# A change to a kernel

A Trainium2 kernel in raw Bass. Each change is traced through the code before it is run; then its result is given, and at the end why.

## The inputs

From the reference program:

~~~python
D_MODEL = 2048
BATCH = 1
SEQ = 256
DEPTH = 1
GRID_W = 64
CTX_LEN = 256
N_MIXERS = 3
N_MOD = 6
MLP_HIDDEN = 4 * D_MODEL
NORM_EPS = 1e-6
FNET_GROUPS = 8
FNET_GROUP_DIM = D_MODEL // FNET_GROUPS
HGRN_EXPAND = 128
HGRN_HEADS = D_MODEL // HGRN_EXPAND
HGRN_DK = HGRN_EXPAND
HGRN_DV = D_MODEL // HGRN_HEADS
HGRN_F = HGRN_HEADS * HGRN_DK
HGRN_CHUNK = 16
DIFF_HEAD_DIM = 128
DIFF_HEADS = D_MODEL // (2 * DIFF_HEAD_DIM)
DIFF_V_DIM = 2 * DIFF_HEAD_DIM
Q_BLOCK = 128
ROPE_BASE = 10000.0
F32 = jnp.float32
HEAD_DIM = 128
D_MIX = D_MODEL
GLA_HEADS = D_MIX // 2 // HEAD_DIM
GLA_DK = HEAD_DIM // 2
GLA_DV = HEAD_DIM
GLA_RANK = 16
GLA_TAU = 16.0
GLA_CHUNK = 64
FOX_HEADS = D_MIX // 4 // HEAD_DIM
FOX_BLOCK = 128
MEM_HEADS = 4
MEM_TOKENS = 256
N_OUT_HEADS = GLA_HEADS + FOX_HEADS + MEM_HEADS
D_FF = 4 * D_MODEL
EPS = 1e-6
_drawn_inputs = setup_inputs
def setup_inputs(seed=0):
    out = dict(first_inputs(seed))
    for name, value in second_inputs(seed + 1).items():
        if name != "x":
            out[name + "_2"] = value
    return out
def setup_inputs(seed=0):
    import zlib
    import numpy as np
    out = dict(_drawn_inputs(seed))
    spreads = {}
    factors = {'b_mod': 3.461,
     'attn_norm_g_2': 3.87,
     'fox_q_norm_g_2': 8.0,
     'fox_k_norm_g_2': 8.0,
     'mem_norm_g_2': 8.0,
     'mem_q_norm_g_2': 8.0,
     'mem_k_norm_g_2': 8.0,
     'out_norm_g_2': 6.7,
     'mlp_norm_g_2': 12.086}
    for name, (base, spread) in spreads.items():
        noise = np.random.default_rng([zlib.crc32(name.encode()), seed]).standard_normal(out[name].shape)
        drawn = base * np.exp(spread * noise) if base else spread * noise
        out[name] = __import__('jax').numpy.asarray(drawn.astype(out[name].dtype))
    for name, factor in factors.items():
        out[name] = (out[name] * factor).astype(out[name].dtype)
    return out
~~~

## The kernel

This version passes the check below. Parts that the changes do not touch are left out, as marked.

~~~python
from contextlib import ExitStack
import concourse.bass as bass
import numpy as np
from concourse import mybir
F32 = mybir.dt.float32
F32R = mybir.dt.float32r
U8 = mybir.dt.uint8
ALU = mybir.AluOpType
ACT = mybir.ActivationFunctionType
AX = mybir.AxisListType
P = 128
D = 2048
S = 256
HALVES = S // P
KT = D // P
# ... lines 16 to 18 left out
RAW = 8
FIRST = 12
QT = FF // D
GQ = D // GC
MODC = 1024
MODN = KT * D // MODC
QUAD = 4
QP = P // QUAD
SC1_QUADS = tuple(n for n in range(32) if n // QUAD not in (3, 7))
G1_QUADS = tuple(n for n in range(32) if n // QUAD not in (1, 7))
# ... lines 29 to 36 stand in the diff
PE_MOD = dict(sc1=SC1_QUADS, sh1=SH1_QUADS, g1=G1_QUADS, sh2=SH2_QUADS)
EPS = 1e-6
NEG = -1e30
# ... lines 40 to 44 left out
def program(nc, x, c, w_mod, b_mod, norm_g, w_mlp_in, w_mlp_out, fnet_w_out, mem, attn_g, w_in, gla_w2, gla_b,
# ... lines 46 to 48 left out
    with ctx:
        sems = {}
        def sem(name):
            if name not in sems:
                sems[name] = ctx.enter_context(nc.semaphore(name))
            return sems[name]
        BASE = 16512
        KB = 1024
        O_WH, O_RAW = 0, 32 * KB
        O_H, O_XT, O_U, O_Y = 80 * KB, 96 * KB, 128 * KB, 160 * KB
# ... lines 59 to 70 left out
        raw_y = at("raw_y", [P, 4, MODC], F32, O_Y)
# ... lines 72 to 79 left out
        acc = [at(f"acc{i}", [P, D], F32, o) for i, o in enumerate((O_ACC0, O_ACC1))]
# ... lines 81 to 108 left out
        pt = at("pt", [P, 4, 2, S], F32, O_H)
# ... lines 110 to 121 left out
        bias = at("bias", [P, 8, S], F32, O_RAW + RAW * 4 * KB + 8 * KB)
# ... lines 123 to 137 left out
        mx, nmx, sm, rs = (const(n, [P, 8], F32) for n in ("mx", "nmx", "sm", "rs"))
        factor = {n: const("factor_" + n, [P, 8], F32) for n in HEAD_NORMS}
        ps = ctx.enter_context(nc.psum_tensor("ps", [P, 8, 512], F32))
# ... lines 141 to 158 left out
        G_MEM, G_FN, G_ML1 = 0, 2, 2 + GQ
# ... lines 160 to 199 left out
        USES = [[cc for cc in range(C_ML1) if SLOT_AT[cc] == s] for s in range(FIRST + 6)]
# ... lines 201 to 215 left out
        def row_loads(engine, part):
# ... lines 217 to 222 left out
            for dst, src in rows_of[part::2]:
                engine.dma_start(dst, src).then_inc(sem(f"rows_in{part}"), 16)
        block = ctx.enter_context(nc.Block())
        @block.sync
        def _(sp):
            def load(cc, view):
                s, use = slot_of(cc)
                before = USES[s][use - 2] if use > 1 else None
                if before in CHUNK_AT:
                    sp.wait_ge(sem("chunk_used"), CHUNK_AT[before] + 1)
                elif before is not None:
                    sp.wait_ge(*mod_used(before))
# ... lines 235 to 276 left out
                    sp.wait_ge(sem("chunk_used"), m0 + (i - RAW + 1))
# ... lines 278 to 309 left out
                sp.wait_ge(sem("evacuated"), G_ML2 + 2 * QT * GQ - GQ + g + 1)
# ... lines 311 to 313 left out
            sp.wait_ge(sem("evacuated"), G_ML2 + 2 * QT * GQ)
# ... lines 315 to 317 left out
        def _(pool):
            pool.memset(ones[:, :], 1.0).then_inc(sem("const_set"), 1)
            pool.memset(eps[:, :], EPS).then_inc(sem("const_set"), 1)
            def seed(n, a, vec):
                t = (acc[0], acc[1], acc2)[a]
                pool.memset(t[:, :], 0.0).then_inc(sem("acc_zero"), 1)
                pool.wait_ge(sem("acc_zero"), n)
                pool.dma_start(t[0:1, :], b_mod[0:1, vec * D:(vec + 1) * D]).then_inc(sem(f"acc{a}_seeded"), 16)
            def side_gain(k, row, half):
                pool.dma_start(slot[:, :], norm_g[0, row:row + 1, half * MODC:(half + 1) * MODC]
                               .to_broadcast([P, MODC])).then_inc(sem("slot_in"), 16)
# ... lines 329 to 335 left out
            pool.wait_ge(sem("evacuated"), 2)
# ... lines 337 to 344 left out
            pool.wait_ge(sem("evacuated"), G_ML1)
            seed(6, 0, 5)
            def side_tile(n2, half):
                if half == 0:
                    pool.wait_ge(sem("slot_used"), n2 * 2 + 2)
                else:
                    pool.wait_ge(sem("slot_used"), n2 * 2 + 3)
# ... lines 352 to 362 stand in the diff
                    pool.wait_ge(sem("turn_in"), 16 * k)
                pool.dma_start(scratch[half].rearrange("(j n) -> j n", n=GC),
                               src[0:2 * QP:QP, half * MODC:half * MODC + GC]).then_inc(sem("turn_out"), 16)
                pool.wait_ge(sem("turn_out"), 16 * (k + 1))
                pool.dma_start(dst[:, half * CH:(half + 1) * CH], scratch[half].rearrange("(c p) -> p c", p=P),
                               allow_slow_non_contiguous=True).then_inc(sem("turn_in"), 16)
            def shift_row(half):
                turned_row(half, s2, acc2, s2_dram, half)
            def bias_row(pair):
# ... lines 372 to 391 stand in the diff
            pool.memset(wsr[:, :, :], 0.0).then_inc(sem("wsr_zero"), 1)
            pool.wait_ge(sem("wsr_zero"), 1)
# ... lines 394 to 424 left out
        def _(pe):
            mm = nc.tensor.matmul
            def T_chunk(G, i, wide, s, split, beside=None, bank=None, at=None):
# ... lines 428 to 430 left out
                def high(t, j):
                    kt = 2 * i + t
                    mm(ps[:, 4 * par + j, :], wh[:, at, t, j * P:(j + 1) * P], flat(xt[:, kt, :, :]), start=kt == 0, stop=kt == KT - 1,
                       skip_group_check=True)
# ... lines 435 to 444 left out
                    last.then_inc(sem("chunk_used"), 1)
                    return
                for t in range(2):
                    kt = 2 * i + t
                    first, end = kt == 0, kt == KT - 1
# ... lines 450 to 457 left out
                last.then_inc(sem("chunk_used"), 1)
# ... lines 459 to 470 left out
                last.then_inc(sem("chunk_used"), 1)
            def bank_free(G):
                if not isinstance(G, int) or G >= 2:
                    pe.wait_ge(sem("evacuated"), G - 1)
            def transposes(build, src, rounds=range(4), drained=None):
# ... lines 476 to 509 left out
            def sum_pair(a, bank, pairs=range(KT // 2)):
                def pair(n):
# ... lines 512 to 515 left out
            def mod_sum(a, bank, halves=(0, 1), kts=None, end=True):
                for kt in kts or range(8 * halves[0], 8 * halves[-1] + 8):
                    last = mm(ps[:, bank, kt:kt + 1], (acc[0], acc[1], acc2)[a][:, kt * P:(kt + 1) * P], ones[:, 0:1], start=True, stop=True,
                              skip_group_check=True)
# ... lines 520 to 583 left out
                    pe.wait_ge(sem("evacuated"), 1)
# ... lines 585 to 613 left out
            pe.wait_ge(sem("evacuated"), 2)
# ... lines 615 to 641 left out
            pe.wait_ge(sem("evacuated"), G_ML1 - 1)
            mod_rows("sh2", C_SH2, 0, 2)
            pe.wait_ge(sem("evacuated"), G_ML1)
# ... lines 645 to 654 left out
                    pe.wait_ge(sem("evacuated"), G_ML1 + 1)
# ... lines 656 to 658 left out
                    pe.wait_ge(sem("evacuated"), G_ML1 + 3)
# ... lines 660 to 665 left out
            def again_sum(pair):
                pe.wait_ge(sem("again_used"), KT * (pair + 1))
                row_sum(acc[1], pair, 2 + pair)
            def mlp(G0, build, ups, between=None):
                def down(s, n, p, e, after=None):
                    pe.wait_ge(sem("evacuated"), s * 4 + p * 2 + (G0 + e - 1))
# ... lines 672 to 679 left out
                    pe.wait_ge(sem("evacuated"), G - 1)
# ... lines 681 to 691 left out
                                done.then_inc(sem("chunk_used"), 1)
# ... lines 693 to 700 left out
                    pe.wait_ge(sem("evacuated"), s * 4 + p * 2 + (G0 + e - 1))
# ... lines 702 to 707 left out
                def first_ready(g):
                    def step(i):
                        if g == 0 and i in (0, 1, 2, 4, 6):
                            pe.wait_ge(sem("x1_lo"), i + 1 if i < 2 else i // 2 + 2)
                        if g in (2, 4) and i == 0:
                            pe.wait_ge(sem("turn_rows"), g // 2)
                        if g == 4 and i % 2 == 0:
                            pe.wait_ge(sem("xt_ready"), 4 + 1 + i // 2)
                    return step
# ... lines 717 to 719 left out
                def quarter(q):
                    with pe.Fori(0, 2) as p:
                        for e in range(2):
                            up(q * 2, p, e)
                    with pe.Fori(0, 2) as p:
                        for e in range(2):
                            down(q * 2 + 1, q, p, e)
                def last_quarter(q):
                    with pe.Fori(0, 2) as p:
# ... lines 729 to 734 left out
                            else:
                                down(q * 2 + 1, q, p, e)
                def with_again(g):
# ... lines 738 to 744 stand in the diff
                    for g in range(2 * GQ):
                        up(g // 4, g % 4 // 2, g % 2, first_ready(g), lambda i: first_beside(g, i))
                    for g in range(GQ):
                        down(2, 0, g // 2, g % 2, with_again(g))
                    with pe.Fori(0, 2) as p:
# ... lines 750 to 752 left out
                else:
                    for g in range(GQ):
                        up(0, g // 2, g % 2, built if g == 0 else None, out_rest if g == 0 else None)
                    with pe.Fori(0, 2) as p:
                        for e in range(2):
                            down(1, 0, p, e)
                    with pe.Fori(1, QT - 1) as q:
# ... lines 760 to 775 left out
            pe.wait_ge(sem("evacuated"), G_WIN - 1)
# ... lines 777 to 798 left out
            def att_level(n):
# ... lines 800 to 806 left out
                for hd in range(8):
                    o64 = 64 * (hd % 2)
                    for tb in range(1 if n == 0 else HALVES):
                        if 0 < n and not diag:
                            later = qd[o64:o64 + 64, hd // 2, tb * P:(tb + 1) * P].rearrange("p (n two m) -> p n two m", two=2, m=m)[:, :, 1, :]
                            at0 = (8 * (hd % 2) + 2 * (hd // 2) + tb) * (P // 2)
                            last = mm(ps[:, 4 + at0 // 512, at0 % 512:at0 % 512 + P // 2].rearrange("p (n m) -> p n m", m=m),
                                      kd[o64:o64 + 64, hd // 2, tb * P:(tb + 1) * P], later, start=True, stop=True)
                            continue
                        col = (4 * (hd % 2) + hd // 2 if n == 0 else 8 * (hd % 2) + 2 * (hd // 2) + tb) * P
                        i0 = P if n == 0 else tb * P
                        last = mm(ps[:, 4 + col // 512, col % 512:col % 512 + P],
                                  ka[o64:o64 + 64, hd // 2, tb * P:(tb + 1) * P],
                                  qa[o64:o64 + 64, hd // 2, i0:i0 + P], start=True, stop=True)
                last.then_inc(sem("lvl_mm"), 1)
            def att_gla_out():
                pe.wait_ge(sem("lvl_out"), len(LEVELS))
                for hd in range(8):
                    o0, o1 = (ps[:, 4 + 2 * (hd // 4) + a, (hd % 4) * P:(hd % 4 + 1) * P] for a in range(HALVES))
                    v0, v1 = (gv[:, a, hd * P:(hd + 1) * P] for a in range(2))
                    at0, off = 8 * (hd % 2) + 2 * (hd // 2), (4 * (hd % 2) + hd // 2) * P
                    mm(o0, sd[:, at0, :], v0, start=hd % 4 == 0, stop=True, skip_group_check=True)
                    mm(o1, flat(soff[:, :, :])[:, off:off + P], v0, start=hd % 4 == 0, stop=False, skip_group_check=True)
                    last = mm(o1, sd[:, at0 + 1, :], v1, start=False, stop=True, skip_group_check=True)
                last.then_inc(sem("gla_mm"), 1)
            def head_turn(src, bank):
                for hd in range(4):
                    for half in range(HALVES):
                        last = nc.tensor.transpose(ps[:, bank + hd // 2, (hd % 2) * S + half * P:(hd % 2) * S + (half + 1) * P],
                                                   src[:, half, hd * P:(hd + 1) * P], ident[:, :])
                return last
            def att_tok_turn(name, k, bank):
                pe.wait_ge(sem("evacuated"), G_WIN + k + 1)
                head_turn(tok, bank).then_inc(sem("tok_turn"), 1)
# ... lines 841 to 857 stand in the diff
            def att_pv(name, val):
# ... lines 859 to 867 stand in the diff
                G = G_WIN + k
                bank_free(G)
# ... lines 870 to 923 left out
                pe.wait_ge(sem("evacuated"), G_WO + g + 1)
# ... lines 925 to 933 left out
                pe.wait_ge(sem("evacuated"), G_WO + g - 1 if g < GQ - 1 else G_WO)
# ... lines 935 to 950 left out
        def _(act):
# ... lines 952 to 957 left out
            for dst, src in consts:
                act.dma_start(dst, src).then_inc(sem("consts_in"), 16)
# ... lines 960 to 962 left out
                    act.wait_ge(sem("chunk_used"), used)
# ... lines 964 to 973 left out
            def root(n):
                act.wait_ge(sem("ssm_ready"), n)
                A(srt[:, :], ssm[:, :], ACT.Sqrt, bias=eps[:, 0:1], scale=1.0 / D).then_inc(sem("rooted"), 1)
            def xt_hi(build, gain, rounds=range(4)):
                for r in rounds:
                    act.wait_ge(sem("turned"), 4 * build + r + 1)
                    for j in range(4):
                        src = ps[:, turn_bank(build, r) + j // 2, (j % 2) * S:(j % 2 + 1) * S]
# ... lines 982 to 985 left out
            A(vtmp[:, :], v("c", KT), ACT.Exp, scale=-1.0).then_inc(sem("c_exp"), 1)
# ... lines 987 to 1022 left out
            act.wait_ge(sem("chunk_used"), CH)
            A(flat(mksq[:, :, :]).rearrange("p (b n) -> p b n", b=2), ps[:, 0:2, :], ACT.Square).then_inc(sem("mksq_ready"), 1)
            A(flat(mkt[:, :, :]).rearrange("p (b n) -> p b n", b=2), ps[:, 0:2, :], ACT.Copy).then_inc(sem("evacuated"), 1)
            for m in range(CH + 4, 2 * CH):
                hi_static(m)
                if m == 2 * CH - 3:
# ... lines 1029 to 1032 left out
                    A(mksq[:, :, :], mksq[:, :, :], ACT.Exp, scale=-0.5).then_inc(sem("mk_root"), 1)
            act.wait_ge(sem("chunk_used"), 2 * CH)
            A(mvt[:, :, :], ps[:, 2:4, :], ACT.Copy).then_inc(sem("evacuated"), 1)
# ... lines 1036 to 1072 left out
                act.wait_ge(sem("chunk_used"), CH * (G_FN + g + 1))
# ... lines 1074 to 1108 left out
                act.wait_ge(sem("chunk_used"), CH * G_ML1 + (28, 28, 30, 32)[r])
# ... lines 1110 to 1128 left out
            def out_hi(g):
                def step(j):
                    if j == 1:
                        act.wait_ge(sem("turned"), 12 + g + 1)
                        for n in range(4):
                            kt = 4 * g + n
                            last = A(xt[:, kt, 0, :], ps[:, 6 + n // 2, (n % 2) * S:(n % 2 + 1) * S], ACT.Copy,
                                     scale=v("mlp", 1, kt))
                        last.then_inc(sem("xt_hi"), 1)
                return step
            def mlp_up(G0, s, n, p, e, copied, between=None):
                hi_run(s * 32 + p * 16 + (CH * (G0 + e) + 4), between)
                act.wait_ge(sem("chunk_used"), s * 32 + p * 16 + CH * (G0 + e + 1))
                b0 = 4 * ((G0 + e) % 2)
                A(tmp[:, :, :], ps[:, b0:b0 + 4, S:2 * S], ACT.Copy).then_inc(sem("up_lo"), 1)
                act.wait_ge(sem("up_sq"), n * 4 + p * 2 + (copied + e + 1))
                A(u[:, bass.ds(p * 8 + 4 * e, 4), 0, :], tmp[:, :, :], ACT.Copy).then_inc(sem("u_hi"), 1)
            def mlp_down(G0, s, p, e, squared, final=False, between=None):
                m0 = s * 32 + p * 16 + (CH * (G0 + e) + 4)
                if final:
                    for j in range(4):
                        hi(4 + j, (4 + j, (m0 + (CH * (FIRST_USES[4 + j] - G_ML1) + 4)) * 2), m0 + (j - CH + 1))
                else:
                    hi_run(m0, between)
                if squared and not final:
                    act.wait_ge(sem("evacuated"), s * 4 + p * 2 + (G0 + e + 1))
                    for a in range(HALVES):
                        A(tmp[:, 2 * a:2 * a + 2, :].rearrange("p a b -> p (a b)"),
                          y[:, a, bass.ds(p * 1024 + e * GC, GC)], ACT.Square,
                          accum_out=ssq[:, a, bass.ds(p * 2 + e, 1)]).then_inc(sem("ysq"), 1)
# ... lines 1159 to 1170 left out
            def summed_row(k, t, half, bank):
                act.wait_ge(sem("turn_mm"), k + 1)
                A(t[0:2 * QP, half * MODC:half * MODC + GC], ps[0:2 * QP, bank, :], ACT.Copy).then_inc(sem("turn_rows"), 1)
            def held_bias(g):
                act.wait_ge(sem("turn_in"), 16 * (g // 2 + 3))
                for b in range(4):
                    last = A(zp[:, g, b, :], zp[:, g, b, :], ACT.Identity, bias=hb[:, 4 * g + b:4 * g + b + 1])
                last.then_inc(sem("held_biased"), 1)
            def held_hi(g):
                act.wait_ge(sem("up_sq"), GQ + g + 1)
                act.wait_ge(sem("chunk_used"), CH * (G_ML1 + 2 * GQ + 3) + 2 * g + 2)
                A(u[:, 4 * g:4 * g + 4, 0, :], zp[:, g, :, :], ACT.Copy).then_inc(sem("u_hi"), 1)
            def mlp1_first():
                for g in range(GQ):
                    for j in range(CH):
# ... lines 1186 to 1188 left out
                        if (g, j) in ((1, 7), (3, 7)):
                            summed_row(g // 2, acc2, g // 2, 0)
                        if (g, j) in ((3, 5), (3, 6)):
                            shifted_hi(j - 5)
                    act.wait_ge(sem("chunk_used"), CH * (G_ML1 + g + 1))
# ... lines 1194 to 1196 left out
                    if j < 2:
                        shifted_hi(2 + j)
                for g in range(GQ):
# ... lines 1200 to 1222 stand in the diff
            def last_squares(a):
                if a == 0:
                    act.wait_ge(sem("half_out"), 1)
                else:
                    act.wait_ge(sem("evacuated"), G_WIN)
# ... lines 1228 to 1257 left out
            def lvl_exp(n):
                act.wait_ge(sem("lvl_d"), n + 1)
                A(eg[:, :, :], eg[:, :, :], ACT.Exp, scale=1.0 / GLA_TAU).then_inc(sem("lvl_e"), 1)
            def head_factor(name, ready, value, bank, scale_of):
                act.wait_ge(sem(ready), value)
                squares = head_sq[name in ("fo", "mo")]
                for n in range(8):
                    half, hd = divmod(n, 4)
                    by = scale_of(half, hd)
                    src = ps[:, bank + half, hd * P:(hd + 1) * P]
# ... lines 1268 to 1274 left out
                A(factor[name][:, :], factor[name][:, :], ACT.Ln, bias=eps[:, 0:1], scale=1.0 / P).then_inc(sem("head_ln"), 1)
                act.wait_ge(sem("head_ln"), n)
                A(factor[name][:, :], factor[name][:, :], ACT.Exp, scale=-0.5).then_inc(sem("head_root"), 1)
            def token_factor(name, k):
                head_factor(name, "chunk_used", CH * (G_WIN + k + 1), 2 * ((G_WIN + k) % 2), lambda half, hd: rstd[:, half:half + 1])
            def soft_factor(name, done):
                act.wait_ge(sem(done + "_rs"), 1)
                head_factor(name, done + "_pv", 1, 4, lambda half, hd: rs[:, 2 * hd + half:2 * hd + half + 1])
            def head_in(name, dst, bank, gain):
                act.wait_ge(sem("tok_turn"), HEAD_INS.index(name) + 1)
                A(flat(dst[:, :, :]).rearrange("p (b n) -> p b n", b=2), ps[:, bank:bank + 2, :], ACT.Copy,
# ... lines 1286 to 1292 left out
            def forget_logs(j):
                if j == 2:
                    act.wait_ge(sem("z_neg"), 2)
                    for t in (eg[:, :, :], fft[32:36, :]):
                        A(t, t, ACT.Exp).then_inc(sem("z_exp"), 1)
                    act.wait_ge(sem("z_exp"), 2)
                    for t in (eg[:, :, :], fft[32:36, :]):
                        A(t, t, ACT.Ln, bias=1.0).then_inc(sem("z_ln"), 1)
# ... lines 1301 to 1307 stand in the diff
                A(gt[:, :, :], zt[:, :, :], ACT.Abs).then_inc(sem("gate_abs"), 1)
                act.wait_ge(sem("gate_abs"), k - 7)
                A(gt[:, :, :], gt[:, :, :], ACT.Exp, scale=-1.0).then_inc(sem("gate_e"), 1)
            def gate_steps(k):
                n = k - 7
                def step(j):
                    if j == 1 and k < 11:
                        gate_exp(k)
                    if j == (2 if k < 11 else 0):
                        act.wait_ge(sem("gate_e"), n)
                        A(gt[:, :, :], gt[:, :, :], ACT.Ln, bias=1.0).then_inc(sem("gate_ln"), 1)
                    if j == (3 if k < 11 else 1):
                        act.wait_ge(sem("gate_log"), n)
                        A(gt[:, :, :], gt[:, :, :], ACT.Exp).then_inc(sem("gate_s"), 1)
                    if (j, k) == (4, 11):
                        gate_hi(3)
                return step
# ... lines 1325 to 1364 left out
                act.wait_ge(sem("evacuated"), G_WO + g + 1)
# ... lines 1366 to 1377 left out
        def _(dve):
            V = nc.vector
            steps = [0]
            def link(ins):
                steps[0] += 1
                ins.then_inc(sem("dve_step"), 1)
                dve.wait_ge(sem("dve_step"), steps[0])
# ... lines 1385 to 1396 left out
            def gemv(vec, c0, n, a):
# ... lines 1398 to 1406 left out
                V.scalar_tensor_tensor(out=t, in0=tile_at(s), scalar=siluc[:, kt:kt + 1], in1=t,
                                       op0=ALU.mult, op1=ALU.add).then_inc(mod_used(mod_c(c0, n))[0], 1)
            folds = [0]
            def fold(vec, c0, half, a, bank):
# ... lines 1411 to 1414 left out
                V.scalar_tensor_tensor(out=t, in0=ps[:, bank:bank + 2, :], scalar=1.0 / QP, in1=t,
                                       op0=ALU.mult, op1=ALU.add).then_inc(sem("rows_folded"), 1)
                folds[0] += 1
                summed[vec, half] = (sem("rows_folded"), folds[0])
            def mean(parts, n, done, value, half=slice(0, HALVES), meanwhile=None):
                dve.wait_ge(sem(done), value)
                V.tensor_reduce(ssm[:, half], ssq[:, half, 0:parts], AX.X, ALU.add).then_inc(sem("ssm_ready"), 1)
# ... lines 1422 to 1437 left out
            def mod_vector(n, dst, bank):
                dve.wait_ge(sem("mod_mm"), n)
                V.tensor_copy(dst, ps[:, bank, 0:KT]).then_inc(sem("mod_out"), 1)
# ... lines 1441 to 1483 left out
                    dve.wait_ge(sem("evacuated"), 1)
# ... lines 1485 to 1558 left out
                last.then_inc(sem("evacuated"), 1)
# ... lines 1560 to 1572 left out
            def residual(n):
                a, b = divmod(n, 2)
                cols = slice(b * 1024, (b + 1) * 1024)
                V.scalar_tensor_tensor(out=h[:, a, cols], in0=y[:, a, cols], scalar=rstd[:, a:a + 1],
                                       in1=h[:, a, cols], op0=ALU.mult, op1=ALU.add).then_inc(sem("h_piece"), 1)
# ... lines 1578 to 1588 left out
            dve.wait_ge(sem("evacuated"), G_ML1)
# ... lines 1590 to 1618 left out
            def side_chunk(s, p, e):
# ... lines 1620 to 1623 left out
                V.scalar_tensor_tensor(out=t, in0=slot[:, :], scalar=siluc[:, bass.ds(s * 2 + p, 1)], in1=t,
                                       op0=ALU.mult, op1=ALU.add).then_inc(sem("slot_used"), 1)
            def side_tile(n):
                dve.wait_ge(sem("slot_in"), n * 16 + 48)
                dve.wait_ge(sem("slot_used"), n + 1)
                t = acc[0][:, n % 2 * MODC:(n % 2 + 1) * MODC]
                V.scalar_tensor_tensor(out=t, in0=slot[:, :], scalar=siluc[:, n // 2:n // 2 + 1], in1=t,
                                       op0=ALU.mult, op1=ALU.add).then_inc(sem("slot_used"), 1)
            def mlp_up(G0, s, n, p, e, copied, halved, side, between=None):
                lo_run(s * 32 + p * 16 + (CH * (G0 + e) + 4), between)
                if side is True:
                    side_chunk(s, p, e)
                elif side is not False:
                    side_tile(side)
                b0 = 4 * ((G0 + e) % 2)
                dve.wait_ge(sem("up_lo"), s * 2 + p * 2 + (halved + e + 1))
                V.tensor_tensor(tmp[:, :, :], ps[:, b0:b0 + 4, 0:S], tmp[:, :, :], ALU.add).then_inc(sem("evacuated"), 1)
                dve.wait_ge(sem("evacuated"), s * 4 + p * 2 + (G0 + e + 1))
                V.scalar_tensor_tensor(out=tmp[:, :, :], in0=tmp[:, :, :], scalar=0.0, in1=tmp[:, :, :],
                                       op0=ALU.max, op1=ALU.mult).then_inc(sem("up_sq"), 1)
                dve.wait_ge(sem("u_hi"), n * 4 + p * 2 + (copied + e + 1))
                w = bass.ds(p * 8 + 4 * e, 4)
                V.tensor_tensor(u[:, w, 1, :], tmp[:, :, :], u[:, w, 0, :].bitcast(F32),
                                ALU.subtract).then_inc(sem("u_lo"), 1)
            def mlp_down(G0, s, p, e, side, onto, first=False, last=False, tail=False, between=None, sides=()):
                m0 = s * 32 + p * 16 + (CH * (G0 + e) + 4)
                early = side and last and p == 1
                if early and e == 0:
                    side_chunk(s, 1, 0)
                if tail and not side:
                    for j in range(4):
                        lo(4 + j, 4 + j, m0 + (j + 1))
                elif tail:
                    for j in range(4):
                        if j == 2:
                            gate(1, (2, 6), 2 + MODN, (0,))
                        lo(4 + j, 4 + j, m0 + (j + 1))
                    return
                else:
                    lo_run(m0, between)
                if early and e == 0:
                    side_chunk(s, 1, 1)
                elif sides:
                    for n in sides:
                        side_tile(n)
                elif side and not early:
                    side_chunk(s, p, e)
                b0 = 4 * ((G0 + e) % 2)
                if tail:
                    for a in range(HALVES):
                        if a == 0:
                            dve.wait_ge(sem("half_mm"), 2)
                        else:
                            dve.wait_ge(sem("chunk_used"), CH * (G_ML2 + QT * 2 * GQ))
                        V.scalar_tensor_tensor(out=onto[:, a, D - GC:], in0=ps[:, b0 + a, :], scalar=rsq[:, a:a + 1],
                                               in1=onto[:, a, D - GC:], op0=ALU.mult,
                                               op1=ALU.add).then_inc(sem("evacuated" if a else "half_out"), 1)
                    return
                dve.wait_ge(sem("chunk_used"), s * 32 + p * 16 + CH * (G0 + e + 1))
                cols = bass.ds(p * 1024 + e * GC, GC)
                if side and first:
                    last_ = V.tensor_copy(onto[:, :, cols], ps[:, b0:b0 + 2, :])
                elif side:
                    last_ = V.tensor_tensor(onto[:, :, cols], onto[:, :, cols], ps[:, b0:b0 + 2, :], ALU.add)
                else:
                    for a in range(HALVES):
                        last_ = V.scalar_tensor_tensor(out=onto[:, a, cols], in0=ps[:, b0 + a, :], scalar=rsq[:, a:a + 1],
                                                       in1=onto[:, a, cols], op0=ALU.mult, op1=ALU.add)
                last_.then_inc(sem("evacuated"), 1)
            def mlp_quarter(G0, ups, q, side, onto, last=False):
                with dve.Fori(0, 2) as p:
                    for e in range(2):
                        mlp_up(G0, q * 2, q, p, e, ups, ups, side)
                if last:
                    for p in range(2):
                        for e in range(2):
                            mlp_down(G0, q * 2 + 1, p, e, side, onto, last=True, tail=p == 1 and e == 1)
                else:
                    with dve.Fori(0, 2) as p:
                        for e in range(2):
                            mlp_down(G0, q * 2 + 1, p, e, side, onto)
            def again(r):
# ... lines 1706 to 1719 stand in the diff
                                       op0=ALU.max, op1=ALU.mult).then_inc(sem("up_sq"), 1)
            def held_lo(g):
                dve.wait_ge(sem("u_hi"), GQ + g + 1)
                w = slice(4 * g, 4 * g + 4)
                V.tensor_tensor(u[:, w, 1, :], zp[:, g, :, :], u[:, w, 0, :].bitcast(F32), ALU.subtract).then_inc(sem("u_lo"), 1)
            def mlp1_first():
                for g in range(GQ):
# ... lines 1727 to 1736 left out
                    V.tensor_tensor(zp[:, g, :, :], ps[:, b0:b0 + 4, 0:S], tmp[:, :, :], ALU.add).then_inc(sem("evacuated"), 1)
                def up_beside(g):
                    def step(j):
                        if j in AGAIN_AT[g]:
                            again(AGAIN_AT[g][j])
                        if g == 0 and j in (1, 2):
# ... lines 1743 to 1768 stand in the diff
                        dve.wait_ge(sem("xt_hi"), 13 + g + 1)
                        for n in range(4):
                            kt = 4 * g + n
                            last = V.scalar_tensor_tensor(out=xt[:, kt, 1, :], in0=ps[:, 6 + n // 2, (n % 2) * S:(n % 2 + 1) * S],
                                                          scalar=v("mlp", 1, kt), in1=xt[:, kt, 0, :].bitcast(F32),
                                                          op0=ALU.mult, op1=ALU.subtract)
                        last.then_inc(sem("xt_ready"), 1)
                    if g == GQ - 1 and j == 5:
                        dve.wait_ge(sem("osqs"), 8)
                        link(V.tensor_reduce(ssm[:, :], ssq[:, :, 0:4], AX.X, ALU.add))
                        link(V.tensor_scalar(ssm[:, :], ssm[:, :], 1.0 / D, EPS, ALU.mult, ALU.add))
                        link(V.reciprocal(rsq[:, :], ssm[:, :]))
                return step
            def gated(g, half=slice(0, HALVES)):
                t = y[:, half, g * GC:(g + 1) * GC]
                V.tensor_tensor(t, t, acc[0][:, g * GC:(g + 1) * GC].rearrange("p (o n) -> p o n", o=1)
                                .to_broadcast([P, half.stop - half.start, GC]), ALU.mult).then_inc(sem("y_gated"), 1)
            def summed_half(a):
# ... lines 1787 to 1789 left out
                    dve.wait_ge(sem("chunk_used"), CH * G_WIN)
                V.tensor_tensor(y[:, a, D - GC:], y[:, a, D - GC:], ps[:, 4 * ((G_WIN - 1) % 2) + a, :],
                                ALU.add).then_inc(sem("evacuated" if a else "half_out"), 1)
            def raw_residual(a, r):
                cols = slice(r * GC, (r + 1) * GC)
                V.scalar_tensor_tensor(out=h[:, a, cols], in0=y[:, a, cols], scalar=rstd[:, a:a + 1],
                                       in1=h[:, a, cols], op0=ALU.mult, op1=ALU.add).then_inc(sem("h_piece"), 1)
# ... lines 1797 to 1853 left out
            def banks(t, n=2):
                return flat(t).rearrange("p (b n) -> p b n", b=n)
# ... lines 1856 to 1864 left out
                last.then_inc(sem("evacuated"), 1)
# ... lines 1866 to 1898 left out
            def lvl_post(n):
                dve.wait_ge(sem("lvl_mm"), n + 1)
                if n == 0:
                    V.tensor_copy(banks(soff[:, :, :]), ps[:, 4:6, :]).then_inc(sem("lvl_out"), 1)
# ... lines 1903 to 1910 left out
                                      ps[:, 4:8, :].rearrange("p b (t n) -> p (b t) n", t=4)).then_inc(sem("lvl_out"), 1)
            def soft(name, pr, masked):
# ... lines 1913 to 1922 stand in the diff
            dve.wait_ge(sem("narrow_mm"), 1)
            V.tensor_tensor(gat[0:16, :], ps[0:16, 4, 0:S], rbc[0:16, :], ALU.mult).then_inc(sem("gat_ready"), 1)
            link(V.tensor_tensor(ffz[32:36, :], ps[32:36, 4, 0:S], rbc[32:36, :], ALU.mult))
            V.tensor_scalar(ffz[32:36, :], ffz[32:36, :], foxb[32:36, 0:1], None, ALU.add).then_inc(sem("gat_ready"), 1)
            fvv = flat(fv[:, :, :]).rearrange("p (a n) -> p a n", a=HALVES)
            def by_token(dst, src):
                for a in range(HALVES):
                    last = V.tensor_scalar(dst[:, a, :], src[:, a, :], rstd[:, a:a + 1], None, ALU.mult)
# ... lines 1931 to 1933 left out
                dve.wait_ge(sem("chunk_used"), CH * G + CH)
                by_token(zt, ps[:, 2 * (G % 2):2 * (G % 2) + 2, :]).then_inc(sem("evacuated"), 1)
            def gate_steps(k):
                n = k - 8
                def step(j):
                    if j == 0 and k < 11:
                        gate_z(k)
# ... lines 1941 to 1947 stand in the diff
                        V.scalar_tensor_tensor(out=gt[:, :, :], in0=zt[:, :, :], scalar=0.0, in1=gt[:, :, :], op0=ALU.min,
                                               op1=ALU.subtract).then_inc(sem("gate_log"), 1)
                    if j == (3 if k < 11 else 1):
                        dve.wait_ge(sem("gate_s"), n + 1)
                        if WIN_GROUPS[k][0] == "gg":
                            link(V.tensor_tensor(gt[:, :, :], zt[:, :, :], gt[:, :, :], ALU.mult))
                        V.tensor_tensor(gt[:, :, :], gt[:, :, :], ot[:, n, :, :], ALU.mult).then_inc(sem("gate_out"), 1)
                    if (j, k) == (4, 11):
                        gate_lo(3)
                return step
            def forget_sums(j):
                if j == 4:
                    dve.wait_ge(sem("z_ln"), 2)
                    for z, t in ((bg[:, :, :], eg[:, :, :]), (ffz[32:36, :], fft[32:36, :])):
                        link(V.scalar_tensor_tensor(out=t, in0=z, scalar=0.0, in1=t, op0=ALU.min, op1=ALU.subtract))
                    for j in range(4):
                        for tb in range(HALVES):
                            r = slice(tb * P, (tb + 1) * P)
                            last = V.tensor_tensor_scan(bg[:, j, r], ones[:, :], eg[:, j, r], 0.0, ALU.mult, ALU.add)
                    link(last)
                    link(V.tensor_tensor_scan(fc[32:36, 0:P], ones[32:36, :], fft[32:36, 0:P], 0.0, ALU.mult, ALU.add))
                    V.tensor_tensor_scan(fc[32:36, P:S], ones[32:36, :], fft[32:36, P:S], fc[32:36, P - 1:P],
                                         ALU.mult, ALU.add).then_inc(sem("fc_ready"), 1)
            for k, (name, off) in enumerate(WIN_GROUPS):
# ... lines 1972 to 2008 left out
                dve.wait_ge(sem("chunk_used"), CH * G + CH)
                bank = 2 * (G % 2)
                src = ps[:, bank:bank + 2, :]
                if name == "gq":
                    normed(qg[:, :, :], src, by=float(64) ** -0.5).then_inc(sem("evacuated"), 1)
                elif name == "gk":
                    normed(kg[:, :, :], src).then_inc(sem("evacuated"), 1)
                elif name == "gv":
                    by_token(gv[:, :, off:off + GC], src).then_inc(sem("evacuated"), 1)
                elif name == "fv":
                    by_token(fvv, src).then_inc(sem("evacuated"), 1)
# ... lines 2020 to 2039 left out
            for g in range(GQ):
                G = G_WO + g
                lo_run(CH * G + 4, out_lo(g - 1) if g else gate_steps(len(WIN_GROUPS) - 1))
                dve.wait_ge(sem("chunk_used"), CH * (G + 1))
# ... lines 2044 to 2046 left out
                V.tensor_tensor(h[:, :, cols], h[:, :, cols], ps[:, (0, 2, 0, 4)[g]:(0, 2, 0, 4)[g] + 2, :],
                                ALU.add).then_inc(sem("evacuated"), 1)
# ... lines 2049 to 2070 left out
def shape_constants():
# ... lines 2072 to 2076 left out
    keys = np.arange(S)
# ... lines 2078 to 2099 left out
~~~

## The check

Each version is built for the chip and then run in the instruction-level simulator with its race detector on. The run must end, and the outputs must be finite and agree with the reference within bounds. A version can fail by a data race, a semaphore race, a deadlock, NaN or inf, wrong values, a read of memory that it has not written, or a refusal by the build. The simulator fills memory that was never written with NaN and refuses most reads of bytes that still belong to an earlier tile. The race detector takes semaphore waits and drains, with what follows from them, as order. Queue order serves between TensorE's matmuls and transposes, except in the row-tile case below; on another engine it does not order a compute instruction's write after an earlier compute instruction's read, whatever the distance. It also counts as data races, when nothing orders them, two engines on one PSUM bank and 32-partition quadrant, reads included; two matmuls from different row tiles of one tiling mode into one bank and quadrant; and two Pool instructions in which different Q7 cores both read or both write the same 16 partitions, the cores being counted from each operand's start partition. A wait on an engine's compute instruction covers its earlier compute instructions. Most reads of SBUF or PSUM bytes last written under another tensor's name are refused, padding included.

## Change 1, to the kernel above

~~~diff
--- before.py
+++ after.py
@@ -29,8 +29,11 @@
 SH1_QUADS = tuple(n for n in range(32) if n // QUAD in (2, 6))
 SH2_QUADS = tuple(n for n in range(32) if n // QUAD == 0)
 AGAIN = [(pair, kt) for pair in range(2) for kt in range(KT)]
-AGAIN_AT = [{1: 0, 3: 1, 5: 2, 7: 3}, {1: 4, 3: 5, 5: 6, 7: 7}, {1: 8, 3: 9, 5: 10, 7: 11}, {1: 12, 3: 13, 5: 14, 7: 15},
-            {1: 16, 2: 17, 3: 18, 5: 19, 6: 20, 7: 21}, {1: 22, 2: 23, 3: 24, 5: 25, 6: 26, 7: 27}, {0: 28, 1: 29, 2: 30, 3: 31}]
+AGAIN_AT = [{1: 0, 2: 1, 3: 2, 5: 3, 7: 4}, {1: 5, 2: 6, 3: 7, 5: 8, 7: 9}, {1: 10, 2: 11, 3: 12, 5: 13, 7: 14}, {1: 15, 2: 16, 3: 17, 5: 18, 7: 19},
+            {1: 20, 3: 21, 5: 22, 7: 23}, {1: 24, 3: 25, 5: 26, 7: 27}, {1: 28, 3: 29, 5: 30, 7: 31}]
+AGAIN_SLOT = [r % 4 if r < 20 else 1 + 2 * (r % 2) for r in range(len(AGAIN))]
+AGAIN_TURN = [AGAIN_SLOT[:r + 1].count(AGAIN_SLOT[r]) for r in range(len(AGAIN))]
+SIDES_AT = [(), (), (), ()] + [(k,) for k in range(4)] + [(4 + 3 * k, 5 + 3 * k, 6 + 3 * k) for k in range(4)]
 HEAD = 8
 AHEAD = 4
 G1_ALONE = 32 - AHEAD
@@ -352,11 +355,12 @@
                 pool.dma_start(slot[:, :], rows(w_mod[0])[:, bass.ds(n2, 1), 5 * D + half * MODC:5 * D + (half + 1) * MODC]
                                .rearrange("p a n -> p (a n)")).then_inc(sem("slot_in"), 16)
             def again_tile(r):
-                if r >= 2:
-                    pool.wait_ge(sem("again_used"), r - 1)
                 pair, kt = AGAIN[r]
-                pool.dma_start(raw_y[:, 1 + 2 * (r % 2), :],
-                               w_mlp_in[0, kt * P:(kt + 1) * P, pair * MODC:(pair + 1) * MODC]).then_inc(sem(f"again_in{r % 2}"), 16)
+                before = [o for o in range(r) if AGAIN_SLOT[o] == AGAIN_SLOT[r]]
+                if before:
+                    pool.wait_ge(sem("again_used"), before[-1] + 1)
+                pool.dma_start(raw_y[:, AGAIN_SLOT[r], :],
+                               w_mlp_in[0, kt * P:(kt + 1) * P, pair * MODC:(pair + 1) * MODC]).then_inc(sem(f"again_in{AGAIN_SLOT[r]}"), 16)
             def turned_row(k, dst, src, scratch, half):
                 pool.wait_ge(sem("turn_rows"), k + 1)
                 if k:
@@ -372,20 +376,25 @@
                 turned_row(2 + pair, hb, acc[1], hb_dram, pair)
             shift_row(0)
             pool.wait_ge(*mod_used(mod_c(C_SH2, MODN - 1)))
-            again_tile(0)
-            again_tile(1)
+            for r in range(4):
+                again_tile(r)
             shift_row(1)
-            issued = 2
-            for k in range(4 * GQ):
+            for r in range(4, 20):
+                again_tile(r)
+            side_tile(0, 0)
+            for r in range(20, 23):
+                again_tile(r)
+            bias_row(0)
+            for k in range(1, 3):
+                again_tile(19 + 4 * k)
                 side_tile(k // 2, k % 2)
-                upto = min(max(AGAIN_AT[k].values()) + 3, len(AGAIN)) if k < len(AGAIN_AT) else issued
-                for r in range(issued, upto):
+                for r in range(20 + 4 * k, 23 + 4 * k):
                     again_tile(r)
-                    if r == KT + 5:
-                        bias_row(0)
-                issued = upto
-                if k == len(AGAIN_AT) - 1:
-                    bias_row(1)
+            again_tile(31)
+            side_tile(1, 1)
+            bias_row(1)
+            for k in range(4, 4 * GQ):
+                side_tile(k // 2, k % 2)
             with pool.Fori(2 * GQ, QT * GQ) as n2:
                 for half in range(2):
                     side_tile(n2, half)
@@ -738,7 +747,7 @@
                     def step(i):
                         if (g, i) == (0, 1):
                             again_sum(0)
-                        if (g, i) == (2, 5):
+                        if (g, i) == (3, 1):
                             again_sum(1)
                     return step
                 if between:
@@ -841,17 +850,20 @@
             def gate_turn(n):
                 pe.wait_ge(sem("gate_out"), n + 1)
                 head_turn(gt, GATE_BANK[n]).then_inc(sem("gate_turn"), 1)
+            def keys_of(name, tb):
+                return (tb + 1) * P if name == "fox" else S
             def att_qk(name, qq, kk):
                 for hd in range(4):
                     for tb in range(HALVES):
-                        last = mm(ps[:, 4 + hd, tb * S:(tb + 1) * S], qq[:, hd, tb * P:(tb + 1) * P], kk[:, hd, :],
+                        n = keys_of(name, tb)
+                        last = mm(ps[:, 4 + hd, tb * S:tb * S + n], qq[:, hd, tb * P:(tb + 1) * P], kk[:, hd, 0:n],
                                   start=tb == 0, stop=True, skip_group_check=True)
                 last.then_inc(sem(name + "_qk"), 1)
             def att_turn(name, pr):
                 pe.wait_ge(sem(name + "_e"), 8)
                 for hd in range(4):
                     for tb in range(HALVES):
-                        for sb_ in range(HALVES):
+                        for sb_ in range(keys_of(name, tb) // P):
                             last = nc.tensor.transpose(ps[:, 4 + hd, sb_ * S + tb * P:sb_ * S + (tb + 1) * P],
                                                        pr[:, 2 * hd + tb, sb_ * P:(sb_ + 1) * P], ident[:, :])
                 last.then_inc(sem(name + "_turn"), 1)
@@ -859,9 +871,10 @@
                 pe.wait_ge(sem(name + "_pt"), 1)
                 for tb in range(HALVES):
                     for hd in range(4):
-                        for sb_ in range(HALVES):
+                        n = keys_of(name, tb) // P
+                        for sb_ in range(n):
                             last = mm(ps[:, 4 + tb, hd * P:(hd + 1) * P], pt[:, hd, sb_, tb * P:(tb + 1) * P], val(sb_, hd),
-                                      start=sb_ == 0 and hd == 0, stop=sb_ == 1, skip_group_check=True)
+                                      start=sb_ == 0 and hd == 0, stop=sb_ == n - 1, skip_group_check=True)
                 last.then_inc(sem(name + "_pv"), 1)
             fvv = flat(fv[:, :, :]).rearrange("p (a n) -> p a n", a=HALVES)
             for k, (name, off) in enumerate(WIN_GROUPS):
@@ -1200,23 +1213,21 @@
                     mlp_up(G_ML1, 1, 0, g // 2, g % 2, 0, rest_shifted if g == 0 else None)
                 def held(g):
                     def step(j):
-                        if (g, j) in ((0, 2), (2, 6)):
-                            summed_row(2 + g // 2, acc[1], g // 2, 2 + g // 2)
+                        if (g, j) in ((0, 3), (3, 3)):
+                            summed_row(2 + g // 3, acc[1], g // 3, 2 + g // 3)
                         if g == 1 and j in (1, 3):
                             held_bias(j // 2)
-                        if g == 3 and j in (1, 2):
-                            held_bias(1 + j)
-                        if g == 3 and j in (3, 4):
-                            held_hi(j - 3)
+                        if g == 3 and j in (4, 5):
+                            held_hi(j - 4)
+                        if g == 3 and j in (6, 7):
+                            held_bias(j - 4)
+                        if g == 4 and j in (1, 2):
+                            held_hi(1 + j)
                     return step
                 for g in range(GQ):
                     mlp_down(G_ML1, 2, g // 2, g % 2, True, between=held(g))
-                    if g == 3:
-                        held_hi(2)
-                        held_hi(3)
-                with act.Fori(0, 2) as p:
-                    for e in range(2):
-                        mlp_down(G_ML1, 3, p, e, True)
+                for g in range(GQ):
+                    mlp_down(G_ML1, 3, g // 2, g % 2, True, between=held(GQ) if g == 0 else None)
             mlp1_first()
             mlp_quarter(G_ML1, 0, 2)
             mlp_quarter(G_ML1, 0, QT - 1, last=True)
@@ -1301,7 +1312,8 @@
             def soft_exp(name, pr):
                 act.wait_ge(sem(name + "_max"), 1)
                 for j in range(8):
-                    A(pr[:, j, :], pr[:, j, :], ACT.Exp, bias=nmx[:, j:j + 1],
+                    n = P if name == "fox" and j % 2 == 0 else S
+                    A(pr[:, j, 0:n], pr[:, j, 0:n], ACT.Exp, bias=nmx[:, j:j + 1],
                       accum_out=sm[:, j:j + 1]).then_inc(sem(name + "_e"), 1)
             def gate_exp(k):
                 act.wait_ge(sem("evacuated"), G_WIN + k + 1)
@@ -1706,14 +1718,16 @@
                 pair, kt = AGAIN[r]
                 if r in (0, KT // 2):
                     dve.wait_ge(sem("turn_in"), 16 * (r // 8 + 1))
-                dve.wait_ge(sem(f"again_in{r % 2}"), 16 * (r // 2 + 1))
-                t, w = acc[1][:, pair * MODC:(pair + 1) * MODC], raw_y[:, 1 + 2 * (r % 2), :]
+                dve.wait_ge(sem(f"again_in{AGAIN_SLOT[r]}"), 16 * AGAIN_TURN[r])
+                t, w = acc[1][:, pair * MODC:(pair + 1) * MODC], raw_y[:, AGAIN_SLOT[r], :]
                 if r == 0 or AGAIN[r - 1][0] != pair:
                     V.tensor_scalar(t, w, s2[:, kt:kt + 1], None, ALU.mult).then_inc(sem("again_used"), 1)
                 else:
                     dve.wait_ge(sem("again_used"), r)
                     V.scalar_tensor_tensor(out=t, in0=w, scalar=s2[:, kt:kt + 1], in1=t, op0=ALU.mult,
                                            op1=ALU.add).then_inc(sem("again_used"), 1)
+                if r == len(AGAIN) - 1:
+                    dve.wait_ge(sem("again_used"), len(AGAIN))
             def held_square(g):
                 dve.wait_ge(sem("held_biased"), g + 1)
                 V.scalar_tensor_tensor(out=zp[:, g, :, :], in0=zp[:, g, :, :], scalar=0.0, in1=zp[:, g, :, :],
@@ -1743,26 +1757,31 @@
                             shifted_lo(1 + j)
                     return step
                 for g in range(GQ):
-                    mlp_up(G_ML1, 1, 0, g // 2, g % 2, 0, 2, g, up_beside(g))
+                    mlp_up(G_ML1, 1, 0, g // 2, g % 2, 0, 2, False, up_beside(g))
                 def down_beside(g):
                     def step(j):
                         if g < 3 and j in AGAIN_AT[GQ + g]:
                             again(AGAIN_AT[GQ + g][j])
-                        if (g, j) in ((2, 5), (2, 6)):
-                            held_square(j - 5)
-                        if (g, j) in ((3, 2), (3, 3)):
-                            held_square(j)
+                        if (g, j) in ((2, 2), (2, 4)):
+                            held_square(j // 2 - 1)
                         if (g, j) in ((3, 5), (3, 6)):
                             held_lo(j - 5)
+                        if (g, j) in ((3, 7), (4, 0)):
+                            held_square(2 + g - 3)
+                        if g == 4 and j in (2, 3):
+                            held_lo(j)
                     return step
                 for g in range(GQ):
-                    mlp_down(G_ML1, 2, g // 2, g % 2, True, y, first=True, between=down_beside(g), sides=(GQ + g,))
-                    if g == 3:
-                        held_lo(2)
-                        held_lo(3)
+                    mlp_down(G_ML1, 2, g // 2, g % 2, True, y, first=True, between=down_beside(g), sides=SIDES_AT[GQ + g])
+                def refill_beside(g):
+                    def step(j):
+                        if g == 0:
+                            down_beside(GQ)(j)
+                        if j in (3, 5):
+                            side_tile(SIDES_AT[2 * GQ + g][j // 2 - 1])
+                    return step
                 for g in range(GQ):
-                    n = 2 * GQ + 2 * g
-                    mlp_down(G_ML1, 3, g // 2, g % 2, True, y, between=lambda j: side_tile(n) if j == 3 else None, sides=(n + 1,))
+                    mlp_down(G_ML1, 3, g // 2, g % 2, True, y, between=refill_beside(g), sides=SIDES_AT[2 * GQ + g][2:])
             def out_lo(g):
                 def step(j):
                     if j == 2:
@@ -1913,10 +1932,16 @@
                 dve.wait_ge(sem(name + "_qk"), 1)
                 src, dst = ps[:, 4:8, :], banks(pr[:, :, :], 4)
                 if masked:
-                    link(V.tensor_tensor(dst, src, banks(bias[:, :, :], 4), ALU.add))
+                    for tb in range(HALVES):
+                        keys = slice(tb * S, tb * S + (tb + 1) * P)
+                        last = V.tensor_tensor(dst[:, :, keys], src[:, :, keys], banks(bias[:, :, :], 4)[:, :, keys], ALU.add)
+                    link(last)
+                    for tb in range(HALVES):
+                        last = V.tensor_reduce(mx[:, tb:8:2], pr[:, tb:8:2, 0:(tb + 1) * P], AX.X, ALU.max)
+                    link(last)
                 else:
                     link(V.tensor_copy(dst, src))
-                link(V.tensor_reduce(mx[:, :], pr[:, :, :], AX.X, ALU.max))
+                    link(V.tensor_reduce(mx[:, :], pr[:, :, :], AX.X, ALU.max))
                 V.tensor_scalar(nmx[:, :], mx[:, :], -1.0, None, ALU.mult).then_inc(sem(name + "_max"), 1)
                 dve.wait_ge(sem(name + "_e"), 8)
                 V.reciprocal(rs[:, :], sm[:, :]).then_inc(sem(name + "_rs"), 1)
@@ -1941,7 +1966,11 @@
                     if j == 1 and k in (8, 10):
                         name = "fox" if k == 8 else "mem"
                         dve.wait_ge(sem(name + "_turn"), 1)
-                        V.tensor_copy(pt[:, :, :, :].rearrange("p h a s -> p h (a s)"), ps[:, 4:8, :]).then_inc(sem(name + "_pt"), 1)
+                        if name == "fox":
+                            V.tensor_copy(pt[:, :, 0, :], ps[:, 4:8, 0:S])
+                            V.tensor_copy(pt[:, :, 1, P:S], ps[:, 4:8, S + P:2 * S]).then_inc(sem(name + "_pt"), 1)
+                        else:
+                            V.tensor_copy(pt[:, :, :, :].rearrange("p h a s -> p h (a s)"), ps[:, 4:8, :]).then_inc(sem(name + "_pt"), 1)
                     if j == (2 if k < 11 else 0):
                         dve.wait_ge(sem("gate_ln"), n + 1)
                         dve.wait_ge(sem("evacuated"), G_WIN + k + 1)
~~~

### Trace

1. Inventory, in diff order.
 - Tables: AGAIN_AT is rescheduled; AGAIN_SLOT, AGAIN_TURN and SIDES_AT are new.
 - Pool again_tile: raw_y slots 0..3 instead of 1 and 3, semaphores again_in0..3. Pool issue order of again, side and bias rows changes.
 - PE: again_sum(1) moves from (2,5) to (3,1). att_qk, att_turn and att_pv skip the fox block of query half 0 with key half 1 (banks 4..7, pr, pt).
 - ACT: summed_row, held_bias and held_hi move; the s=3 downs are unrolled; soft_exp is narrowed.
 - DVE: again's waits, a wait after r=31, held_square, held_lo and side_tile places, soft's add and max, and the fox pt copy.

2. Tables. AGAIN_AT gives ups 0-4, 5-9, 10-14, 15-19 and downs 20-23, 24-27, 28-31, so 32 tiles in order. AGAIN_SLOT is 0,1,2,3 repeating through r=19, then r=20 slot 1, r=21 slot 3, up to r=31 slot 3. AGAIN_TURN for r=20 counts 1,5,9,13,17,20, which is 6; the wait is 96 on again_in1, and exactly six DMAs go there. One DMA per semaphore is in flight, because r=20 is issued after again_used >= 18 (r=17). Neither a shared count nor a slot overwrite arises.

3. Do raw_y slots 0 and 2 collide with y? raw_y sits at O_Y, 4 KiB per slot, so slots 0 and 2 are y columns 0..1023 of the two halves, and slots 1 and 3 are columns 1024..2047. The s=2 down g=0 copies into y columns 0..511. The last reads of slots 0 and 2 are r=16 and r=18; again(20) to again(23) run in the same group and wait again_used >= 20 to 23, so those reads are complete. Down g=2 writes columns 1024..1535, bytes of slots 1 and 3; r=31 ran at j=7 and `dve.wait_ge(sem("again_used"), len(AGAIN))` covers it. DMA landings are covered too, since each again waits its own again_in.

4. What held slots 0 and 2 before tile 0? Pool waits mod_used of the last sh2 chunk, and a wait covers that engine's earlier instructions. PE_MOD gives sh2 tiles 0..3 to PE, so the last chunks are DVE's. The placement of chunks in raw_y slots is left out; this remains a small uncertainty.

5. Pool order against DVE. Pool: again 0-3, shift_row(1), again 4-19, side 0, again 20-22, bias 0, again 23, side 1, again 24-26, again 27, side 2, again 28-30, again 31, side 3, bias 1, side 4 onward. again(4) is wanted at up g=0, j=7 and needs shift_row(1), whose row comes from ACT's first pass at (3,7). again(22) waits used 21, met at down (0,1). bias 0 needs turn_rows 3: ACT (0,3) waits turn_mm 3, from PE (0,1), which waits again_used 16, reached in up g=3. The chunks PE needs for i=1 were converted one group earlier (the +4 offset in m0). DVE asks for tile 23 only at (0,7). No cycle.

6. Side tiles. DVE consumes 0,1,2,3 in the s=2 downs, then (4,5,6), (7,8,9), (10,11,12), (13,14,15): at j=3, at j=5 (5//2-1 = 1), and the third through `[2:]`. That is sixteen, as Pool's first 4*GQ. Pool tile 2 waits slot_used 4, produced by tile 1 after two gains, at the end of down g=1; DVE needs tile 2 at the end of g=2. DVE tile n waits slot_used n+1, which is tile n-2 done, the previous writer of the same acc[0] half. `side is not False` skips the ups. Counts agree.

7. The second bias row. Tile 31 is used at (2,7), giving 32; PE (3,1) sums into bank 3; ACT (3,3) gives turn_rows 4; Pool reaches bias 1 after side 3, which waits slot_used 5 from tile 2. turn_in becomes 64, wanted by held_bias(2) at ACT (3,6). Is bank 3 free? Downs use only b0 and b0+1 with b0 0 or 4, so neither bank 2 nor bank 3 meets an evacuation read.

8. Held groups. held_square(0) at (2,2) and (1) at (2,4) follow held_bias at ACT (1,1) and (1,3). held_hi(0) and (1) at ACT (3,4) and (3,5) wait chunk_used of group 3 plus 2 and plus 4; those four chunks were ready earlier. DVE held_lo(0) and (1) at (3,5) and (3,6) wait u_hi 5 and 6. held_square(2) at (3,7) waits ACT (3,6); held_square(3) is `2 + 4 - 3` at (4,0). held_hi(2) at ACT (4,1) needs up_sq 7, held_hi(3) at (4,2) needs 8 and group 3 complete, and all that group's chunks were converted by j=3. held_lo(2) and (3) follow at (4,2) and (4,3).

9. Could PE deadlock if it waits for all of u_lo before s=3? ACT's hi for j=3 needs chunk_used G*8, the previous group only, and the held steps finish by then; no. Could PE read u groups 2 and 3 too early? Of their chunks 4..7, 4 and 5 are converted at (4,0) and (4,1), now before held_lo(2). Safety rests on PE's u_lo wait in lines 672 to 679, left out. A wait on u_lo is needed anyway for group 0, but its count is unseen.

10. Unrolled ACT s=3 downs: p=g//2, e=g%2 visit the same four pairs, with the same ysq increments.

11. Fox scores. tb=0 writes bank columns 0..127 with start, tb=1 columns 256..511 without; the bits are clear there, so it overwrites. The DVE slices are 0:128 and 256:512, exactly what was written. Max reads pr[:, 0:8:2, 0:128] and pr[:, 1:8:2, 0:256]; link(last) completes both adds first, and both reduces before nmx. Exp for even j covers 128 keys. The omitted keys lie in the future for queries 0..127 and carried NEG, hence weight 0; sums are unchanged.

12. Fox turn and PV. Transposes fill columns 0:128, 128:256 and 384:512. The copies take 0:256 and S+P:2*S = 384:512. PV for tb=0 uses sb_ 0 only with stop at n-1=0; tb=1 uses pt[:, hd, 1, 128:256], written. The first copy has no semaphore, but fox_pt on the later DVE copy covers it. No unwritten PSUM or SBUF byte is read, and each PV bank still has one start, at hd 0. mem keeps full widths.

13. acc[1]'s second half is first written at r=16, now in up g=3 instead of the first down. Its earlier readers are left out; the first half was already overwritten at r=0, which makes a late reader unlikely.

14. Weighing: slots, counts and the fox block close on printed lines. The riskiest new access is down g=2's write over raw_y slots 1 and 3, closed by the wait for again_used 32. What remains is a possible data race through the hidden u_lo wait or acc[1]'s earlier readers. The forecast is a pass.

Verdict before the run: it passes the check (chance of passing: 80 in 100).

### Result

The version passed the check. It also gave the right result on a Trainium2 chip.

## Why change 1 passed

A near version failed with a data race:

~~~text
RaceCondition: Single-core race (core 0)
WRITE(y_58) without proper synchronization with prior op READ(raw_y_50) which is DVE instruction #455, but this WRITE is only synchronized with DVE instructions through #452.
[cut]
~~~

From that version to this one:

~~~diff
--- before.py
+++ after.py
@@ -1727,4 +1727,6 @@
                     V.scalar_tensor_tensor(out=t, in0=w, scalar=s2[:, kt:kt + 1], in1=t, op0=ALU.mult,
                                            op1=ALU.add).then_inc(sem("again_used"), 1)
+                if r == len(AGAIN) - 1:
+                    dve.wait_ge(sem("again_used"), len(AGAIN))
             def held_square(g):
                 dve.wait_ge(sem("held_biased"), g + 1)
~~~

The fragile place is the reuse of `raw_y` as `y`. By the table, slot 3 feeds `again(31)` at (2,7). The same group's `V.tensor_copy(onto[:, :, cols], ps[:, b0:b0 + 2, :])` then writes y columns 1024..1535, bytes of slots 1 and 3. Both are DVE instructions, and by the check's rule queue order does not place a write after an earlier read. `again(31)` waits only `again_used` 31, which covers reads through `again(30)`.

Before the change, PE ran `again_sum(1)` at (2,5). Its wait for 32 preceded later matmuls of group 2, so DVE's `chunk_used` wait before the copy also covered the last read. Moving it to (3,1) removes that path.

The added `dve.wait_ge(sem("again_used"), len(AGAIN))` restores the order. Without it the near version reported `WRITE(y_58)` against `READ(raw_y_50)`, DVE #455, synchronized only through #452. Likely #455 is the read of r=31 and #452 is at or after that of r=30; the message names neither. The rule comes from the check and the message.

The trace in hindsight. The forecast was right. Step 3 decided it: it found the write over slots 1 and 3 in down g=2 and named the wait for 32, the very line missing from the near version. It did not say that moving `again_sum(1)` is what made that wait necessary.

Recounted: r=20 has turn 6 and wait 96; tile 1 brings `slot_used` to 4; `held_bias(2)` waits for 64; the fox turn ends with columns 384:512.

Steps 4, 9 and 13 rested on left-out lines: `raw_y` placement of the sh2 chunks, PE's `u_lo` wait, and earlier readers of acc[1]. The pass settles all three for the checker.

To carry over. When a cross-engine wait moves later and a buffer is then overwritten under another name, check what orders the last read before that write, even when one Vector engine issues both.
